# A change to a kernel

A Trainium2 kernel in Tile. Each change is traced through the code before it is run; then its result is given, and at the end why.

## The inputs

From the reference program:

~~~python
D_MODEL = 1024
BATCH = 1
SEQ = 512
DEPTH = 2
N_BRANCH = 4
BRANCH_W = 256
SGU_GROUPS = 4
SGU_GD = BRANCH_W // SGU_GROUPS
SGU_CHUNK = 128
ATT_HEADS = 4
ATT_HD = 64
IDX_HEADS = 8
IDX_HD = 64
TOPK_MAX = 256
QBLOCK = 128
ROPE_THETA = 10000.0
MLSTM_HEADS = 4
MLSTM_HD = 64
MLSTM_CHUNK = 128
CONV_WIDTH = 3
D_FF = 4 * D_MODEL
EPS = 1e-6
SPLIT_SIZES = (
    BRANCH_W, BRANCH_W,
    ATT_HEADS * ATT_HD, ATT_HEADS * ATT_HD, ATT_HEADS * ATT_HD,
    IDX_HEADS * IDX_HD, IDX_HD, IDX_HEADS,
    MLSTM_HEADS * MLSTM_HD, MLSTM_HEADS * MLSTM_HD, MLSTM_HEADS * MLSTM_HD, MLSTM_HEADS * MLSTM_HD,
    MLSTM_HEADS, MLSTM_HEADS,
    BRANCH_W, BRANCH_W, BRANCH_W,
    N_BRANCH * D_MODEL,
)
IN_W = sum(SPLIT_SIZES)
kernel_name = "hybrid_gated_parallel_mixers"
_drawn_inputs = setup_inputs
def setup_inputs(seed: int = 0) -> dict:
    key = jax.random.key(seed)
    ks = jax.random.split(key, 20)
    f32 = jnp.float32
    def nrm(k, shape, scale):
        return jax.random.normal(k, shape, f32) * scale
    def gain(k, shape):
        return 1.0 + 0.02 * jax.random.normal(k, shape, f32)
    f_bias = jnp.linspace(3.0, 6.0, MLSTM_HEADS, dtype=f32)[None, :] + 0.1 * jax.random.normal(ks[11], (DEPTH, MLSTM_HEADS), f32)
    return {
        "x": nrm(ks[0], (BATCH, SEQ, D_MODEL), 1.0),
        "ln_mix": gain(ks[1], (DEPTH, D_MODEL)),
        "w_in": nrm(ks[2], (DEPTH, D_MODEL, IN_W), D_MODEL ** -0.5),
        "sgu_norm": gain(ks[3], (DEPTH, BRANCH_W)),
        "sgu_w": nrm(ks[4], (DEPTH, SGU_GROUPS, SGU_CHUNK, SGU_CHUNK), SGU_CHUNK ** -0.5),
        "sgu_b": gain(ks[5], (DEPTH, SGU_GROUPS, SGU_CHUNK)),
        "q_norm": gain(ks[6], (DEPTH, ATT_HD)),
        "k_norm": gain(ks[7], (DEPTH, ATT_HD)),
        "kidx_norm": gain(ks[8], (DEPTH, IDX_HD)),
        "mlstm_i_bias": nrm(ks[10], (DEPTH, MLSTM_HEADS), 0.1),
        "mlstm_f_bias": f_bias,
        "mlstm_norm": gain(ks[12], (DEPTH, MLSTM_HEADS * MLSTM_HD)),
        "conv_w": nrm(ks[13], (DEPTH, CONV_WIDTH, BRANCH_W), CONV_WIDTH ** -0.5),
        "w_branch": nrm(ks[14], (DEPTH, N_BRANCH, BRANCH_W, D_MODEL), BRANCH_W ** -0.5),
        "w_out": nrm(ks[15], (DEPTH, D_MODEL, D_MODEL), D_MODEL ** -0.5),
        "ln_mlp": gain(ks[16], (DEPTH, D_MODEL)),
        "w_up": nrm(ks[17], (DEPTH, D_MODEL, D_FF), D_MODEL ** -0.5),
        "w_down": nrm(ks[18], (DEPTH, D_FF, D_MODEL), D_FF ** -0.5),
    }
def setup_inputs(seed=0):
    import zlib
    import numpy as np
    out = dict(_drawn_inputs(seed))
    spreads = {}
    factors = {'sgu_norm': 8.0,
     'sgu_b': 6.31,
     'q_norm': 8.0,
     'k_norm': 8.0,
     'kidx_norm': 6.444,
     'mlstm_i_bias': 8.0,
     'mlstm_norm': 7.934}
    for name, (base, spread) in spreads.items():
        noise = np.random.default_rng([zlib.crc32(name.encode()), seed]).standard_normal(out[name].shape)
        drawn = base * np.exp(spread * noise) if base else spread * noise
        out[name] = __import__('jax').numpy.asarray(drawn.astype(out[name].dtype))
    for name, factor in factors.items():
        out[name] = (out[name] * factor).astype(out[name].dtype)
    return out
~~~

## The kernel

This version passes the check below.

~~~python
from contextlib import ExitStack
import numpy as np
import concourse.bass as bass
import concourse.tile as tile
from concourse import mybir
F32 = mybir.dt.float32
F32R = mybir.dt.float32r
BF16 = mybir.dt.bfloat16
AF = mybir.ActivationFunctionType
ALU = mybir.AluOpType
AX = mybir.AxisListType
PSUM = bass.MemoryType.PSUM
P = 128
D = 1024
T = 512
NL = 2
KD = D // P
NC = T // P
FF = 4096
EPS = 1e-6
SENT = -3.4e38
NEG = -3.0e38
NWARM = 10
WB = (2, 3)
BIG = 1e30
COL = dict(a_u=0, a_v=256, b_q=512, b_k=768, b_v=1024, b_qi=1280, b_ki=1792, b_wi=1856,
           c_q=1864, c_k=2120, c_v=2376, c_o=2632, c_i=2888, c_f=2892, d_b=2896,
           d_c=3152, d_x=3408, g=3664)
G1 = list(range(COL["b_qi"], COL["b_qi"] + 512))
G2 = (list(range(COL["b_ki"], COL["b_ki"] + 72)) + list(range(COL["c_i"], COL["c_i"] + 8))
      + list(range(COL["b_q"], COL["b_q"] + 256)))
G3 = list(range(COL["b_k"], COL["b_k"] + 512))
G4 = list(range(COL["c_v"], COL["c_v"] + 512))
G5 = list(range(COL["a_v"], COL["a_v"] + 256))
GATE_ORDER = (0, 3, 2, 1)
def chunk_plan():
    plan = []
    def tok(cols, kk):
        for k in range(0, KD, kk):
            plan.append(("w_in", (k * P, (k + kk) * P), cols))
    def fm(c0):
        plan.append(("w_in", (0, D), list(range(c0, c0 + P))))
    tok(G1, 2)
    tok(G2, 2)
    tok(G3, 2)
    for n in ("c_q", "c_k"):
        fm(COL[n]); fm(COL[n] + P)
    tok(G4, 2)
    tok(G5, 4)
    fm(COL["a_u"]); fm(COL["a_u"] + P)
    for i in range(2):
        for n in ("d_c", "d_x", "d_b"):
            fm(COL[n] + i * P)
    for n in GATE_ORDER:
        for m in range(KD):
            g0 = COL["g"] + n * D + m * P
            plan.append(("gate", n, m, list(range(g0, g0 + P))))
    for m in range(KD):
        plan.append(("w_out", (0, D), list(range(m * P, m * P + P))))
    for hf in range(2):
        for j in range(16):
            f0 = hf * 2048 + j * P
            plan.append(("w_up", (0, D), list(range(f0, f0 + P))))
        for m in range(KD):
            for q in range(2):
                r0 = hf * 2048 + q * D
                plan.append(("w_down", (r0, r0 + D), list(range(m * P, m * P + P))))
    return plan
WCH = 10 * P
def chunk_shape(ch):
    if ch[0] == "gate":
        return 10, P
    return (ch[1][1] - ch[1][0]) // P, len(ch[2])
CO = {}
_o = 0
for _n, _w in (("ident", 128), ("tri", 128), ("negP", 128), ("bigP", 128), ("bigT", 128),
               ("cos", 256), ("sin", 256)):
    CO[_n] = (_o, _o + _w)
    _o += _w
NCONST = _o
LO = {}
_o = 0
for _n, _w in (("ln_mix", 8), ("ln_mlp", 8), ("sgu_norm", 2), ("mlstm_norm", 2), ("conv", 6),
               ("qn", 64), ("qn_s", 64), ("kn", 64), ("kn_s", 64), ("xn", 64), ("xn_s", 64),
               ("ib", 4), ("fb", 4)):
    LO[_n] = (_o, _o + _w)
    _o += _w
NLP = _o
class Paced:
    def __init__(self, tc, eng, at):
        self._tc, self._eng, self._at = tc, eng, at
        self._dep = mybir.DependencyInfo(mybir.DependencyClass.NoSync, mybir.DependencyReason.SCHED_ONLY)
    def __getattr__(self, name):
        f = getattr(self._eng, name)
        def call(*a, **k):
            r = f(*a, **k)
            if self._at["side"] and self._at["mm"] is not None:
                self._tc.add_manual_dep(ins_of(r), ins_of(self._at["mm"]).name, self._dep, reason="pace")
            return r
        return call
def ins_of(r):
    return getattr(r, "ins", r)
def trunk(tc, x_in, wall, consts, lps, sgus, out):
    nc = tc.nc
    at = dict(mm=None, side=False)
    V, S, G, T_ = (Paced(tc, e, at) for e in (nc.vector, nc.scalar, nc.gpsimd, nc.tensor))
    HP = tc.high_priority
    plan = chunk_plan()
    with ExitStack() as es:
        def pool(name, **kw):
            return es.enter_context(tc.tile_pool(name=name, bufs=1, **kw))
        cpool, hpool, wpool = pool("cpool"), pool("hpool"), pool("wpool")
        psum = pool("psum", space=PSUM)
        PSB = dict(mm=4, ms=4)
        def mmtile(name, tag="mm"):
            return psum.tile([P, 512], F32, name=name, tag=tag, bufs=PSB[tag])
        x_dram = [x_in] + [nc.dram_tensor(f"x_{l}_dram", (KD, P, T), F32, kind="Internal").ap()
                           for l in range(1, NL)]
        xs = [None]
        def open_x():
            xs[0] = ExitStack()
            xp = xs[0].enter_context(tc.tile_pool(name="xp", bufs=1, side="right"))
            return [xp.tile([P, T], F32, name=f"x{k}") for k in range(KD)]
        cst = cpool.tile([P, NCONST], F32, name="cst")
        x = open_x()
        lp0 = cpool.tile([P, NLP], F32, name="lp", tag="lp")
        nc.scalar.dma_start(lp0[:, 0:16], lps[0, :, 0:16])
        def load_x0(k):
            if k < 2:
                with HP():
                    nc.sync.dma_start(x[k], x_in[k])
            else:
                nc.sync.dma_start(x[k], x_in[k])
            if k == 1:
                nc.scalar.dma_start(cst, consts)
                nc.scalar.dma_start(lp0[:, 16:], lps[0, :, 16:])
        def co(n):
            return cst[:, CO[n][0]:CO[n][1]]
        ident, tri, bigP, bigT, negP = co("ident"), co("tri"), co("bigP"), co("bigT"), co("negP")
        cosT = co("cos").rearrange("p (c d) -> p c d", d=64)
        sinT = co("sin").rearrange("p (c d) -> p c d", d=64)
        ones = cpool.tile([P, 1], F32, name="ones")
        V.memset(ones, 1.0 / D)
        warm = hpool.tile([P, T], F32, name="warm", tag="acc").bitcast(BF16)[:, 0:T]
        V.memset(warm, 0.0)
        S.activation(warm[:, 0:1], ones, AF.Tanh)
        pw = mmtile("warm")
        for _ in range(NWARM):
            T_.matmul(pw, warm[:, 0:P], warm, start=True, stop=True)
        nhalf = cpool.tile([P, 64], F32, name="nhalf")
        G.memset(nhalf, -0.5)
        def rpow(out_, in_):
            n = in_.shape
            G.tensor_tensor(out_, in_, nhalf[0:n[0], 0:n[1]], ALU.pow)
        off = [0]
        pos = [0]
        def next_w():
            kk, n = chunk_shape(plan[pos[0] % len(plan)])
            pos[0] += 1
            L = kk * n
            raw = wpool.tile([P, WCH], F32, name="raw", tag="raw", bufs=WB[0])
            hi = wpool.tile([P, WCH], F32R, name="whi", tag="whi", bufs=WB[1])
            lo = wpool.tile([P, WCH], F32R, name="wlo", tag="wlo", bufs=WB[1])
            src = wall[off[0]:off[0] + P * L].rearrange("(p l) -> p l", l=L)
            off[0] += P * L
            with HP():
                nc.sync.dma_start(raw[:, :L], src)
                S.copy(hi[:, :L], raw[:, :L])
                V.tensor_sub(lo[:, :L], raw[:, :L], hi[:, :L].bitcast(F32))
            return (hi[:, :L].rearrange("p (k n) -> p k n", n=n),
                    lo[:, :L].rearrange("p (k n) -> p k n", n=n))
        def mm3(o, ah, al, bh, bl, start, stop):
            T_.matmul(o, ah, bh, start=start, stop=False)
            T_.matmul(o, ah, bl, start=False, stop=False)
            r = T_.matmul(o, al, bh, start=False, stop=stop)
            if not at["side"]:
                at["mm"] = r
        def pmm(o, a, b, start=True, stop=True):
            T_.matmul(o, a, b, start=start, stop=stop)
        def ptr(o, i):
            n = i.shape[0]
            T_.transpose(o, i, ident[0:n, 0:n])
        side = []
        def tick():
            at["side"] = True
            for g in list(side):
                if next(g, side) is side:
                    side.remove(g)
            at["side"] = False
        def flush():
            while side:
                tick()
        def fm_group(pt, w_h, w_l, bh, bl, k0=0, n=KD, first=True, last=True):
            for k in range(n):
                mm3(pt, w_h[:, k], w_l[:, k], bh[k0 + k], bl[k0 + k], first and k == 0, last and k == n - 1)
                if k == n // 2 - 1 or k == n - 1:
                    tick()
        def norm(x, gain, hh, hl, load=None):
            acc = hpool.tile([P, T], F32, name="acc", tag="acc")
            for k in range(KD):
                g = gain[:, k:k + 1]
                if load:
                    load(k)
                with HP():
                    S.activation(hh[k], x[k], AF.Identity, scale=g)
                    V.scalar_tensor_tensor(hl[k], x[k], g, hh[k].bitcast(F32), ALU.mult, ALU.subtract)
                    if k == 0:
                        S.activation(acc, x[k], AF.Square)
                    else:
                        sq = hpool.tile([P, T], F32, name="sq", tag="sq", bufs=2)
                        S.activation(sq, x[k], AF.Square)
                        V.tensor_add(acc, acc, sq)
            rs = hpool.tile([P, 4], F32, name="rs", tag="rs")
            t4 = hpool.tile([P, 4], F32, name="t4", tag="t4")
            rb = hpool.tile([P, T], F32, name="rb", tag="rb")
            def gen():
                yield
                yield
                pa = mmtile("pa", "ms")
                for c in range(NC):
                    pmm(pa[:, c:c + 1], acc[:, c * P:(c + 1) * P], ones)
                with HP():
                    V.tensor_scalar(t4, pa[:, 0:4], EPS, None, ALU.add)
                    rpow(rs, t4)
                yield
                pb = mmtile("pb", "ms")
                for c in range(NC):
                    pmm(pb[:, c * P:(c + 1) * P], rs[:, c:c + 1].to_broadcast([P, P]), ident)
                with HP():
                    S.copy(rb, pb)
            side.append(gen())
            return rs, rb
        def htiles():
            return ([hpool.tile([P, T], F32R, name=f"hh{k}", tag=f"hh{k}") for k in range(KD)],
                    [hpool.tile([P, T], F32R, name=f"hl{k}", tag=f"hl{k}") for k in range(KD)])
        for l in range(NL):
            lpt = lp0
            if l > 0:
                lpt = cpool.tile([P, NLP], F32, name="lp", tag="lp")
                nc.scalar.dma_start(lpt, lps[l])
            def lp(n):
                return lpt[:, LO[n][0]:LO[n][1]]
            hh, hl = htiles()
            rs, rb = norm(x, lp("ln_mix"), hh, hl, load_x0 if l == 0 else None)
            xs[0].close()
            with ExitStack() as em:
                x = mixer(tc, em, locals())
            hh, hl = htiles()
            _, rb = norm(x, lp("ln_mlp"), hh, hl)
            with tc.tile_pool(name="ap", bufs=1) as ap:
                for hf in range(2):
                    ah, al = [], []
                    def relu2(j, pt):
                        u = ap.tile([P, T], F32, name="u", tag="u", bufs=2)
                        a = ap.tile([P, T], F32, name="a", tag="a", bufs=2)
                        ah.append(ap.tile([P, T], F32R, name=f"ah{j}", tag=f"ah{j}"))
                        al.append(ap.tile([P, T], F32R, name=f"al{j}", tag=f"al{j}"))
                        with HP():
                            V.scalar_tensor_tensor(u, pt, 0.0, rb, ALU.max, ALU.mult)
                            S.activation(a, u, AF.Square)
                            S.copy(ah[j], a)
                            V.tensor_sub(al[j], a, ah[j].bitcast(F32))
                    for j in range(16):
                        w_h, w_l = next_w()
                        pt = mmtile("up")
                        fm_group(pt, w_h, w_l, hh, hl)
                        if hf == 0 and j == 0:
                            first = pt
                            continue
                        if hf == 0 and j == 1:
                            relu2(0, first)
                        relu2(j, pt)
                    for m in range(KD):
                        pt = mmtile("dn")
                        for q in range(2):
                            w_h, w_l = next_w()
                            fm_group(pt, w_h, w_l, ah, al, q * 8, 8, q == 0, q == 1)
                        with HP():
                            V.tensor_add(x[m], x[m], pt)
                            if hf == 1:
                                nc.sync.dma_start(out[m] if l == NL - 1 else x_dram[l + 1][m], x[m])
        xs[0].close()
def mixer(tc, em, env):
    nc = tc.nc
    HP = tc.high_priority
    (V, S, G, T_, l, mmtile, next_w, mm3, pmm, ptr, side, tick, flush, fm_group, rpow, lp, hh, hl, rs, rb, ident, tri, bigP, bigT, negP, cosT, sinT,
     sgus, open_x, x_dram) = (
        env[n] for n in ("V", "S", "G", "T_", "l", "mmtile", "next_w", "mm3", "pmm", "ptr", "side", "tick", "flush", "fm_group", "rpow", "lp", "hh", "hl", "rs", "rb",
                         "ident", "tri", "bigP", "bigT", "negP", "cosT", "sinT", "sgus",
                         "open_x", "x_dram"))
    yp = em.enter_context(tc.tile_pool(name="yp", bufs=1))
    def et(name):
        return yp.tile([P, T], F32, name=name, tag="e", bufs=8)
    def ytile(n):
        return (yp.tile([P, 2, T], F32R, name=f"yh{n}", tag="yh", bufs=3),
                yp.tile([P, 2, T], F32R, name=f"yl{n}", tag="yl", bufs=3))
    tscope = ExitStack()
    tp = tscope.enter_context(tc.tile_pool(name="tp", bufs=1))
    def tt(shape, name, bufs=1, tag=None):
        return tp.tile(shape, F32, name=name, tag=tag or name, bufs=bufs)
    def half(h):
        return slice((h % 2) * 64, (h % 2) * 64 + 64)
    def blk(c):
        return slice(c * P, (c + 1) * P)
    def wait(n):
        for _ in range(n):
            yield
    def tok_proj(n, kk, chunks, tags):
        pts = {c: mmtile("tk", tags[i]) for i, c in enumerate(chunks)}
        for k0 in range(0, KD, kk):
            w_h, w_l = next_w()
            for c in chunks:
                for k in range(kk):
                    mm3(pts[c][:, :n], hh[k0 + k][:, blk(c)], hl[k0 + k][:, blk(c)], w_h[:, k], w_l[:, k],
                        k0 + k == 0, k0 + k == KD - 1)
                if c % 2 == 1:
                    tick()
        return pts
    def fm_proj():
        w_h, w_l = next_w()
        pt = mmtile("fm")
        fm_group(pt, w_h, w_l, hh, hl)
        return pt
    def split_ps(hi, lo, src):
        S.copy(hi, src)
        V.tensor_sub(lo, src, hi.bitcast(F32))
    def hv(t):
        return t.rearrange("p (h d) -> p h d", d=64)
    def rot(out_, src, cos, sin, t, hi=False):
        def go():
            V.tensor_mul(out_, src, cos)
            V.tensor_mul(t[:, :, 0:32], src[:, :, 32:64], sin[:, :, 0:32])
            V.tensor_mul(t[:, :, 32:64], src[:, :, 0:32], sin[:, :, 32:64])
        if hi:
            with HP():
                go()
        else:
            go()
        V.tensor_add(out_, out_, t)
    MM4 = ["mm"] * 4
    MS4 = ["ms"] * 4
    pq = tok_proj(512, 2, [1, 2, 3], MM4)
    qr = {}
    for c in (1, 2, 3):
        qr[c], t = et(f"qr{c}"), et("qt")
        rot(hv(qr[c]), hv(pq[c]), cosT[:, c:c + 1].to_broadcast([P, 8, 64]),
            sinT[:, c:c + 1].to_broadcast([P, 8, 64]), hv(t), hi=True)
    psm = tok_proj(336, 2, range(4), MS4)
    sm = tt([P, 4, 80], "sm")
    qe = [et("qe0"), et("qe1")]
    for c in range(4):
        with HP():
            S.activation(sm[:, c], psm[c][:, 0:80], AF.Identity, scale=rs[:, c:c + 1])
            S.activation(qe[c // 2][:, (c % 2) * 256:(c % 2) * 256 + 256], psm[c][:, 80:336], AF.Identity,
                         scale=rs[:, c:c + 1])
    rsh = tt([P, 4], "rsh")
    V.tensor_scalar(rsh, rs, 0.5, None, ALU.mult)
    def table(n):
        t = et("tab")
        tv = t.rearrange("p (i c d) -> p i c d", i=2, d=64)
        G.tensor_tensor(tv[:, 0], cosT, lp(n + "n").unsqueeze(1).to_broadcast([P, 4, 64]), ALU.mult)
        G.tensor_tensor(tv[:, 1], sinT, lp(n + "n_s").unsqueeze(1).to_broadcast([P, 4, 64]), ALU.mult)
        return tv[:, 0], tv[:, 1]
    wx = tt([P, 4, 8], "wx")
    V.scalar_tensor_tensor(wx, sm[:, :, 64:72], 0.125 * 8 ** -0.5, rs.unsqueeze(2).to_broadcast([P, 4, 8]),
                           ALU.mult, ALU.mult)
    qiT = {}
    def rtile(name):
        return tp.tile([P, T], F32R, name=name, tag="ix", bufs=8)
    kiT = rtile("kiH"), rtile("kiL")
    def indexer_prep():
        ct, st = table("x")
        ki = sm[:, :, 0:64]
        mu = tt([P, 4], "mu")
        va = tt([P, 4], "va")
        V.tensor_reduce(mu, ki, AX.X, ALU.add)
        V.tensor_scalar(mu, mu, 1.0 / 64, None, ALU.mult)
        V.tensor_sub(ki, ki, mu.unsqueeze(2).to_broadcast([P, 4, 64]))
        t = et("kt1")
        t1, t2 = hv(t[:, 0:256]), hv(t[:, 256:512])
        V.tensor_mul(t1, ki, ki)
        V.tensor_reduce(va, t1, AX.X, ALU.add)
        V.tensor_scalar(va, va, 1.0 / 64, EPS, ALU.mult, ALU.add)
        rpow(va, va)
        rot(t1, ki, ct, st, t2)
        kid = et("kid")
        V.tensor_mul(kid.rearrange("p (c r d) -> p c r d", r=2, d=64),
                     t1.unsqueeze(2).to_broadcast([P, 4, 2, 64]),
                     va.unsqueeze(2).unsqueeze(3).to_broadcast([P, 4, 2, 64]))
        for c in (1, 2, 3):
            pk = mmtile("qiT", "ms")
            for j in range(4):
                ptr(pk[:, blk(j)], qr[c][:, blk(j)])
            qiT[c] = rtile("qiH"), rtile("qiL")
            split_ps(*qiT[c], pk)
            yield
        yield
        pk = mmtile("kiT", "ms")
        for c in range(4):
            ptr(pk[:, blk(c)], kid[:, blk(c)])
        split_ps(*kiT, pk)
        yield from wait(3)
    def indexer(b, sco):
        W = (b + 1) * P
        for h in range(8):
            pt = mmtile("ix", "ms")
            mm3(pt[:, :W], qiT[b][0][half(h), blk(h // 2)], qiT[b][1][half(h), blk(h // 2)],
                kiT[0][half(h), :W], kiT[1][half(h), :W], True, True)
            rel = tt([P, T], "rel", 3, "X")
            S.activation(rel[:, :W], pt[:, :W], AF.Relu)
            w = wx[:, b, h:h + 1]
            if h == 0:
                V.tensor_scalar(sco[:, :b * P], rel[:, :b * P], w, 0.0, ALU.mult, ALU.add)
                V.scalar_tensor_tensor(sco[:, b * P:], rel[:, b * P:W], w, negP, ALU.mult, ALU.add)
            else:
                V.scalar_tensor_tensor(sco, rel[:, :W], w, sco, ALU.mult, ALU.add)
            if h % 2 == 1:
                yield
    def top(sco, per):
        m8 = tt([P, 8], "m8", 3)
        for r in range(16):
            V.max(m8, sco)
            V.match_replace(sco, m8, sco, SENT)
            if r % per == per - 1:
                yield
        V.tensor_scalar(sco, sco, SENT, BIG, ALU.not_equal, ALU.mult)
    def attention(sel, yb):
        yt, Ls, pTs = {}, {}, {}
        def softmax(b, h):
            W = (b + 1) * P
            pt = mmtile("lg", "ms")
            j = h // 2
            mm3(pt[:, :W], qkT[0][half(h), j, blk(b)], qkT[1][half(h), j, blk(b)],
                qkT[0][half(h), 2 + j, :W], qkT[1][half(h), 2 + j, :W], True, True)
            L = rtile("L").bitcast(F32)
            mn = tt([P, 1], "mn", 2)
            se = tt([P, 1], "se", 4)
            V.tensor_tensor_reduce(L[:, :W], pt[:, :W], sel[b], 1.0, 3.4e38, ALU.add, ALU.min, mn)
            S.activation(L[:, :W], L[:, :W], AF.Exp, bias=mn, scale=-1.0, accum_out=se)
            V.reciprocal(se, se)
            Ls[b, h] = (L, se)
        def transp(b, h):
            W = (b + 1) * P
            pk = mmtile("pT", "ms")
            for s in range(b + 1):
                ptr(pk[:, blk(s)], Ls[b, h][0][:, blk(s)])
            pT = rtile("pT").bitcast(F32)
            S.copy(pT[:, :W], pk[:, :W])
            pTs[b, h] = pT
        def values(b, h):
            if h == 0:
                yt[b] = tt([P, 4, 64], "yt", 2)
            po = mmtile("av", "ms")
            for s in range(b + 1):
                pmm(po[:, 0:64], pTs[b, h][:, blk(s)], vt[:, s, h * 64:(h + 1) * 64], s == 0, s == b)
            V.tensor_scalar(yt[b][:, h], po[:, 0:64], Ls[b, h][1], None, ALU.mult)
        def out(b):
            pk = mmtile("yT", "ms")
            y2 = yt[b].rearrange("p h d -> p (h d)")
            for j in range(2):
                ptr(pk[:, blk(j)], y2[:, blk(j)])
            pv = pk[:, 0:256].rearrange("p (j t) -> p j t", j=2)
            yh, yl = yb[0][:, :, blk(b)], yb[1][:, :, blk(b)]
            S.copy(yh, pv)
            V.tensor_sub(yl, pv, yh.bitcast(F32))
        seq = [(b, h) for b in range(4) for h in range(4)]
        for i in range(len(seq) + 3):
            if i >= 3 and seq[i - 3][1] == 3:
                out(seq[i - 3][0])
            if 2 <= i < len(seq) + 2:
                values(*seq[i - 2])
            if 1 <= i < len(seq) + 1:
                transp(*seq[i - 1])
            if i < len(seq):
                softmax(*seq[i])
            yield
    lfs = []
    def forget_gates():
        s16 = [P, 4, 4]
        ip, fp, th, zz, z2, pl, lf, gc = (tt(s16, "c_" + n) for n in ("ip", "fp", "th", "zz", "z2", "pl", "lf", "gc"))
        V.tensor_add(ip, sm[:, :, 72:76], lp("ib").unsqueeze(1).to_broadcast(s16))
        V.tensor_add(fp, sm[:, :, 76:80], lp("fb").unsqueeze(1).to_broadcast(s16))
        S.activation(th, fp, AF.Tanh, scale=0.5)
        V.scalar_tensor_tensor(th, th, -1.0, th, ALU.mult, ALU.max)
        V.tensor_scalar(zz, th, 3.0, None, ALU.add)
        V.reciprocal(zz, zz)
        V.tensor_scalar(th, th, -1.0, 1.0, ALU.mult, ALU.add)
        V.tensor_mul(zz, zz, th)
        V.tensor_mul(z2, zz, zz)
        V.tensor_scalar(pl, z2, 1.0 / 17, None, ALU.mult)
        for d in (15, 13, 11, 9, 7, 5, 3):
            V.scalar_tensor_tensor(pl, pl, 1.0 / d, z2, ALU.add, ALU.mult)
        V.scalar_tensor_tensor(pl, pl, 1.0, zz, ALU.add, ALU.mult)
        V.tensor_scalar(fp, fp, 0.0, None, ALU.min)
        V.scalar_tensor_tensor(lf, pl, -2.0, fp, ALU.mult, ALU.add)
        lfs.extend((ip, lf, gc))
        yield
    def mlstm(yc):
        def finish(c, h2):
            pk = mmtile("hT", "ms")
            mn = lp("mlstm_norm")
            for j in range(2):
                ptr(pk[:, blk(j)], h2[:, blk(j)])
            for j in range(2):
                yh, yl = yc[0][:, j, blk(c)], yc[1][:, j, blk(c)]
                S.activation(yh, pk[:, blk(j)], AF.Identity, scale=mn[:, j:j + 1])
                V.scalar_tensor_tensor(yl, pk[:, blk(j)], mn[:, j:j + 1], yh.bitcast(F32), ALU.mult, ALU.subtract)
        ip, lf, gc = lfs
        pb = mmtile("bc", "ms")
        pmm(pb[:, 0:16], tri, lf.rearrange("p c h -> p (c h)"))
        V.tensor_sub(gc, ip, pb[:, 0:16].rearrange("p (c h) -> p c h", h=4))
        mst = tt([4, 5], "mst")
        V.memset(mst, 0.0)
        rows = {}
        def row_part(c):
            pr = mmtile("br", "ms")
            pmm(pr[0:4, 0:P], lf[:, c], tri)
            ptr(pr[0:4, P:2 * P], ip[:, c])
            br, gr, Gr, R = tt([4, P], "br"), tt([4, P], "gr"), tt([4, P], "Gr", 2), tt([4, 3, P], "R", 2)
            V.tensor_copy(br, pr[0:4, 0:P])
            V.tensor_sub(gr, pr[0:4, P:2 * P], br)
            V.tensor_tensor_scan(Gr, gr, gr, mst[:, c:c + 1], ALU.max, ALU.max)
            V.tensor_add(mst[:, c + 1:c + 2], br[:, P - 1:P], Gr[:, P - 1:P])
            V.tensor_scalar(R[:, 0], Gr, -1.0, mst[:, c:c + 1], ALU.mult, ALU.add)
            V.tensor_scalar(R[:, 1], gr, Gr[:, P - 1:P], None, ALU.subtract)
            V.scalar_tensor_tensor(R[:, 2], br, -1.0, Gr, ALU.mult, ALU.subtract)
            rows[c] = (Gr, R)
        yield
        row_part(0)
        yield from wait(4)
        Cp = None
        prev = None
        for c in range(4):
            Gr, R = rows[c]
            pe_ = mmtile("cols", "ms")
            for i in range(3):
                ptr(pe_[:, i * 4:i * 4 + 4], R[:, i])
            for h in range(4):
                pmm(pe_[half(h), 12 + h // 2:13 + h // 2], ident[0:4, h:h + 1].to_broadcast([4, 64]),
                    R[:, 0, P - 1:P])
            E3 = tt([P, 14], "E3", 2)
            S.activation(E3, pe_[:, 0:14], AF.Exp)
            pg = mmtile("Gb", "ms")
            for h in range(4):
                pmm(pg[:, blk(h)], ident[0:4, h:h + 1].to_broadcast([4, P]), Gr)
            X = tt([P, 4, P], "X", 3)
            for h in range(4):
                V.scalar_tensor_tensor(X[:, h], pg[:, blk(h)], gc[:, c, h:h + 1], bigT, ALU.subtract, ALU.max)
            S.activation(X, X, AF.Exp, scale=-1.0)
            yield from wait(2)
            for r in range(2):
                pS = mmtile("S", "ms")
                for i in range(2):
                    pmm(pS[:, blk(i)], ckT[half(r), i, blk(c)], cqT[half(r), i, blk(c)])
                V.tensor_mul(X[:, r::2], X[:, r::2], pS[:, 0:256].rearrange("p (h j) -> p h j", h=2))
            nd = tt([P, 4, 65], "nd", 2)
            if c > 0:
                for r in range(2):
                    pi = mmtile("inter", "ms")
                    for i in range(2):
                        pmm(pi[:, i * 65:(i + 1) * 65], cqT[half(r), i, blk(c)], Cp[half(r), i])
                    V.tensor_mul(nd[:, r::2], pi[:, 0:130].rearrange("p (h d) -> p h d", h=2),
                                 E3[:, r:4:2].unsqueeze(2).to_broadcast([P, 2, 65]))
            if c < 3:
                pk = mmtile("ktok", "ms")
                for j in range(2):
                    ptr(pk[:, blk(j)], ckT[:, j, blk(c)])
                kw = tt([P, 4, 64], "kw", 2, "kh")
                V.tensor_mul(kw, hv(pk[:, 0:256]), E3[:, 4:8].unsqueeze(2).to_broadcast([P, 4, 64]))
                row_part(c + 1)
            yield from wait(3)
            if prev is not None:
                finish(*prev)
            pn = mmtile("intra", "ms")
            for h in range(4):
                pmm(pn[:, h * 65:(h + 1) * 65], X[:, h], vaug[:, c, h])
            pnv = pn[:, 0:260].rearrange("p (h d) -> p h d", h=4)
            if c > 0:
                V.tensor_add(nd, nd, pnv)
            else:
                V.tensor_copy(nd, pnv)
            if c < 3:
                pu = mmtile("U", "ms")
                for h in range(4):
                    pmm(pu[half(h), (h // 2) * 65:(h // 2) * 65 + 65], kw[:, h], vaug[:, c, h])
                Cn = tt([P, 2, 65], "Cn", 2)
                if c == 0:
                    V.tensor_copy(Cn, pu[:, 0:130].rearrange("p (i d) -> p i d", i=2))
                else:
                    for i in range(2):
                        V.scalar_tensor_tensor(Cn[:, i], Cp[:, i], E3[:, 12 + i:13 + i],
                                               pu[:, i * 65:(i + 1) * 65], ALU.mult, ALU.add)
                Cp = Cn
            dn = tt([P, 4], "dn", 2)
            dv = nd[:, :, 64]
            V.scalar_tensor_tensor(dn, dv, -1.0, dv, ALU.mult, ALU.max)
            V.tensor_tensor(dn, dn, E3[:, 8:12], ALU.max)
            V.reciprocal(dn, dn)
            hc = tt([P, 4, 64], "hc", 2, "kh")
            V.tensor_mul(hc, nd[:, :, 0:64], dn.unsqueeze(2).to_broadcast([P, 4, 64]))
            S.activation(nd[:, :, 0:64], hc, AF.Square)
            V.tensor_reduce(dn, nd[:, :, 0:64], AX.X, ALU.add)
            V.tensor_scalar(dn, dn, 1.0 / 64, EPS, ALU.mult, ALU.add)
            rpow(dn, dn)
            V.tensor_scalar(dn, dn, 0.5, None, ALU.mult)
            V.tensor_mul(hc, hc, dn.unsqueeze(2).to_broadcast([P, 4, 64]))
            h2 = hc.rearrange("p h d -> p (h d)")
            V.scalar_tensor_tensor(h2, to[:, c], 1.0, h2, ALU.add, ALU.mult)
            prev = (c, h2)
            yield from wait(2)
        yield from wait(2)
        finish(*prev)
    sel = {0: bigP}
    def select():
        yield from indexer_prep()
        for b in (1, 2, 3):
            sel[b] = tt([P, (b + 1) * P], f"sco{b}")
            yield from indexer(b, sel[b])
            if b == 1:
                side.append(tops())
    def tops():
        for b, per in ((1, 2), (2, 1), (3, 1)):
            yield from top(sel[b], per)
    qkT = tp.tile([P, 4, T], F32R, name="qkH"), tp.tile([P, 4, T], F32R, name="qkL")
    def qk_prep(i, n, src):
        ssq = tt([P, 16], "ssq", 2)
        ct, st = table(n)
        for c2 in range(2):
            t = et("sqh")
            S.activation(t, src[c2], AF.Square)
            V.tensor_reduce(ssq[:, c2 * 8:c2 * 8 + 8], hv(t), AX.X, ALU.add)
        V.tensor_scalar(ssq, ssq, 1.0 / 64, EPS, ALU.mult, ALU.add)
        rpow(ssq, ssq)
        if i == 0:
            V.tensor_scalar(ssq, ssq, -0.125, None, ALU.mult)
        rots = []
        for c2 in range(2):
            r_, t = et("rr"), et("rt")
            for j in range(2):
                c = c2 * 2 + j
                s_ = slice(j * 256, j * 256 + 256)
                rot(hv(r_[:, s_]), hv(src[c2][:, s_]), ct[:, c:c + 1].to_broadcast([P, 4, 64]),
                    st[:, c:c + 1].to_broadcast([P, 4, 64]), hv(t[:, s_]))
            V.tensor_mul(hv(r_), hv(r_), ssq[:, c2 * 8:c2 * 8 + 8].unsqueeze(2).to_broadcast([P, 8, 64]))
            rots.append(r_)
        for _ in range(5):
            yield
        for c2, r_ in enumerate(rots):
            yield
            pk = mmtile("qkT", "ms")
            for j in range(4):
                ptr(pk[:, blk(j)], r_[:, blk(j)])
            for j in range(2):
                c = c2 * 2 + j
                o = (slice(None), slice(2 * i, 2 * i + 2), blk(c))
                split_ps(qkT[0][o], qkT[1][o], pk[:, j * 256:j * 256 + 256].rearrange("p (j t) -> p j t", j=2))
    side.append(forget_gates())
    side.append(select())
    side.append(qk_prep(0, "q", qe))
    kvp = tok_proj(512, 2, range(4), MM4)
    ke = [et("ke0"), et("ke1")]
    vt = tt([P, 4, 256], "vt")
    for c in range(4):
        with HP():
            S.activation(ke[c // 2][:, (c % 2) * 256:(c % 2) * 256 + 256], kvp[c][:, 0:256], AF.Identity,
                         scale=rs[:, c:c + 1])
            S.activation(vt[:, c], kvp[c][:, 256:512], AF.Identity, scale=rs[:, c:c + 1])
    side.append(qk_prep(1, "k", ke))
    cqT = tt([P, 2, T], "cqT")
    ckT = tt([P, 2, T], "ckT")
    for i in range(2):
        pt = fm_proj()
        with HP():
            V.tensor_mul(cqT[:, i], pt, rb)
    for i in range(2):
        pt = fm_proj()
        with HP():
            V.scalar_tensor_tensor(ckT[:, i], pt, 0.125, rb, ALU.mult, ALU.mult)
    pvo = tok_proj(512, 2, range(4), MM4)
    vaug = tt([P, 4, 4, 65], "vaug")
    to = tt([P, 4, 256], "to")
    G.memset(vaug[:, :, :, 64:65], 1.0)
    for c in range(4):
        with HP():
            S.activation(vaug[:, c, :, 0:64], hv(pvo[c][:, 0:256]), AF.Identity, scale=rs[:, c:c + 1])
            S.activation(to[:, c], pvo[c][:, 256:512], AF.Tanh, scale=rsh[:, c:c + 1])
    yc = ytile(2)
    side.append(mlstm(yc))
    def gelu2(v, sq):
        S.activation(sq, v, AF.Square)
        V.tensor_scalar(sq, sq, 0.044715, 1.0, ALU.mult, ALU.add)
        V.tensor_mul(sq, sq, v)
        S.activation(sq, sq, AF.Tanh, scale=float(np.sqrt(2 / np.pi)))
        V.scalar_tensor_tensor(v, sq, 1.0, v, ALU.add, ALU.mult)
    ya = ytile(0)
    pav = tok_proj(256, 4, range(4), MM4)
    v2 = [et("v20"), et("v21")]
    for c in range(4):
        with HP():
            S.activation(v2[c // 2][:, (c % 2) * 256:(c % 2) * 256 + 256], pav[c][:, :256], AF.Identity,
                         scale=rs[:, c:c + 1])
    vs = tt([P, 4], "vs")
    for c2 in range(2):
        t = et("gv")
        gelu2(v2[c2], t)
        for j in range(2):
            s_ = slice(j * 256, j * 256 + 256)
            c = c2 * 2 + j
            S.activation(t[:, s_], v2[c2][:, s_], AF.Square, accum_out=vs[:, c:c + 1])
    V.tensor_scalar(vs, vs, 1.0 / 1024, EPS, ALU.mult, ALU.add)
    rpow(vs, vs)
    for c in range(4):
        s_ = slice((c % 2) * 256, (c % 2) * 256 + 256)
        V.tensor_scalar(v2[c // 2][:, s_], v2[c // 2][:, s_], vs[:, c:c + 1], 0.5, ALU.mult, ALU.mult)
    wt = et("wt")
    bb = et("bb")
    nc.scalar.dma_start(wt, sgus[l, :, 0:512])
    nc.scalar.dma_start(bb[:, 0:256], sgus[l, :, 512:768])
    wtv = wt.rearrange("p (g t) -> p g t", g=4)
    G.tensor_tensor(wtv, wtv, tri.unsqueeze(1).to_broadcast([P, 4, P]), ALU.mult)
    gn = tt([P, 2], "gn")
    G.tensor_scalar(bb[:, 0:256], bb[:, 0:256], 0.5, None, ALU.mult)
    G.tensor_scalar(gn, lp("sgu_norm"), 0.5, None, ALU.mult)
    def sgu_mix(i, u2, t):
        yield
        pt = mmtile("mix", "ms")
        for c in range(4):
            for j in range(2):
                g = 2 * i + j
                o = (c % 2) * 256 + g * 64
                pmm(pt[half(j), blk(c)], v2[c // 2][:, o:o + 64], wtv[:, g])
        V.scalar_tensor_tensor(t.rearrange("p (c t) -> p c t", c=4), pt.rearrange("p (c t) -> p c t", c=4),
                               gn[:, i:i + 1], bb[:, i * P:i * P + P].unsqueeze(1).to_broadcast([P, 4, P]),
                               ALU.mult, ALU.add)
        V.tensor_mul(t, t, u2)
        S.copy(ya[0][:, i], t)
        V.tensor_sub(ya[1][:, i], t, ya[0][:, i].bitcast(F32))
    for i in range(2):
        pt = fm_proj()
        u2, t = et("u2"), et("gu")
        with HP():
            V.tensor_mul(u2, pt, rb)
        gelu2(u2, t)
        side.append(sgu_mix(i, u2, t))
    yd = ytile(3)
    cw = lp("conv")
    for i in range(2):
        dc, z, db, t = et("dc"), et("z"), et("db"), et("cv")
        for j, dst in enumerate((dc, z, db)):
            pt = fm_proj()
            with HP():
                V.tensor_mul(dst, pt, rb)
        V.tensor_mul(z, z, dc)
        V.tensor_scalar(t, z, cw[:, 4 + i:5 + i], None, ALU.mult)
        V.scalar_tensor_tensor(t[:, 1:], z[:, :T - 1], cw[:, 2 + i:3 + i], t[:, 1:], ALU.mult, ALU.add)
        V.scalar_tensor_tensor(t[:, 2:], z[:, :T - 2], cw[:, i:1 + i], t[:, 2:], ALU.mult, ALU.add)
        V.tensor_mul(t, t, db)
        S.copy(yd[0][:, i], t)
        V.tensor_sub(yd[1][:, i], t, yd[0][:, i].bitcast(F32))
    merged = []
    def gates(n, y, gi, last=None):
        yh, yl = y
        for m in range(KD):
            w_h, w_l = next_w()
            pg = mmtile("g")
            fm_group(pg, w_h, w_l, hh, hl)
            pp = mmtile("p")
            for k in range(2):
                mm3(pp, w_h[:, KD + k], w_l[:, KD + k], yh[:, k], yl[:, k], k == 0, k == 1)
            gs = yp.tile([P, T], F32, name="gs", tag="gs", bufs=2)
            if gi == 0:
                merged.append(et(f"mg{m}"))
            with HP():
                V.tensor_mul(gs, pg, rb)
                S.activation(gs, gs, AF.Tanh, scale=0.5)
                if gi == 0:
                    V.scalar_tensor_tensor(merged[m], gs, 1.0, pp, ALU.add, ALU.mult)
                else:
                    V.scalar_tensor_tensor(gs, gs, 1.0, pp, ALU.add, ALU.mult)
                    V.tensor_add(merged[m], merged[m], gs)
                if last:
                    mh, ml = last
                    S.activation(mh[m], merged[m], AF.Copy, scale=0.5)
                    V.scalar_tensor_tensor(ml[m], merged[m], 0.5, mh[m].bitcast(F32), ALU.mult, ALU.subtract)
    gates(0, ya, 0)
    yb = ytile(1)
    side.append(attention(sel, yb))
    gates(3, yd, 1)
    gates(2, yc, 2)
    flush()
    tscope.close()
    x = open_x()
    for k in range(KD):
        nc.sync.dma_start(x[k], x_dram[l][k])
    mp = em.enter_context(tc.tile_pool(name="mp", bufs=1))
    mh = [mp.tile([P, T], F32R, name=f"mh{m}") for m in range(KD)]
    ml = [mp.tile([P, T], F32R, name=f"ml{m}") for m in range(KD)]
    gates(1, yb, 3, (mh, ml))
    for m in range(KD):
        w_h, w_l = next_w()
        pt = mmtile("wo")
        for k in range(KD):
            mm3(pt, w_h[:, k], w_l[:, k], mh[k], ml[k], k == 0, k == KD - 1)
        with HP():
            V.tensor_add(x[m], x[m], pt)
    return x
def _consts():
    c = np.zeros((P, NCONST), np.float32)
    i = np.arange(P)
    def put(n, a):
        c[:, CO[n][0]:CO[n][1]] = a
    put("ident", np.eye(P))
    tri = i[:, None] <= i[None, :]
    put("tri", tri)
    put("negP", np.where(tri.T, 0.0, NEG))
    put("bigP", np.where(tri.T, 0.0, BIG))
    put("bigT", np.where(tri, 0.0, BIG))
    inv = np.float32(10000.0) ** (-np.arange(32, dtype=np.float32) * np.float32(2.0) / np.float32(64))
    ang = (np.arange(T, dtype=np.float32)[:, None] * inv[None, :].astype(np.float32)).astype(np.float32)
    co, si = np.cos(ang).astype(np.float32), np.sin(ang).astype(np.float32)
    cos = np.concatenate([co, co], 1).reshape(NC, P, 64).transpose(1, 0, 2)
    sin = np.concatenate([-si, si], 1).reshape(NC, P, 64).transpose(1, 0, 2)
    put("cos", cos.reshape(P, 256))
    put("sin", sin.reshape(P, 256))
    return c
def _pack(inp):
    a = {n: np.asarray(v) for n, v in inp.items()}
    plan = chunk_plan()
    parts = []
    for l in range(NL):
        for ch in plan:
            if ch[0] == "gate":
                _, n, m, cols = ch
                b = np.concatenate([a["w_in"][l][:, cols], a["w_branch"][l, n][:, m * P:(m + 1) * P]], 0)
            else:
                mat, (r0, r1), cols = ch
                b = a[mat][l][r0:r1][:, cols]
            parts.append(b.reshape(b.shape[0] // P, P, -1).transpose(1, 0, 2).reshape(-1))
    wall = np.concatenate(parts)
    lps = np.zeros((NL, P, NLP), np.float32)
    sgus = np.zeros((NL, P, 768), np.float32)
    def bc(v):
        return np.broadcast_to(v[None, :], (P, v.shape[0]))
    def sw(v):
        return np.concatenate([v[32:], v[:32]])
    for l in range(NL):
        def put(n, v):
            lps[l, :, LO[n][0]:LO[n][1]] = v
        put("ln_mix", a["ln_mix"][l].reshape(8, P).T)
        put("ln_mlp", a["ln_mlp"][l].reshape(8, P).T)
        put("sgu_norm", a["sgu_norm"][l].reshape(2, P).T)
        put("mlstm_norm", a["mlstm_norm"][l].reshape(2, P).T)
        put("conv", a["conv_w"][l].reshape(6, P).T)
        for n, s in (("qn", "q_norm"), ("kn", "k_norm"), ("xn", "kidx_norm")):
            put(n, bc(a[s][l]))
            put(n + "_s", bc(sw(a[s][l])))
        put("ib", bc(a["mlstm_i_bias"][l]))
        put("fb", bc(a["mlstm_f_bias"][l]))
        b = a["sgu_b"][l].reshape(2, 2, 1, P)
        b = np.broadcast_to(b, (2, 2, 64, P)).transpose(1, 2, 0, 3).reshape(P, 256)
        sgus[l, :, 0:512] = a["sgu_w"][l].transpose(2, 0, 1).reshape(P, 512)
        sgus[l, :, 512:768] = b
    xT = np.ascontiguousarray(a["x"].reshape(T, KD, P).transpose(1, 2, 0))
    return dict(x=xT, wall=wall, consts=_consts(), lps=lps, sgus=sgus)
def kernel(**inputs):
    import concourse.bacc as _bacc
    import concourse.tile as _tile
    from concourse import mybir as _mybir
    from concourse.bass_utils import run_bass_kernel_spmd as _run
    nc = _bacc.Bacc("TRN2", target_bir_lowering=False, num_devices=1)
    packed = _pack(inputs)
    arrays, args = {}, []
    for name in ("x", "wall", "consts", "lps", "sgus"):
        arr = np.ascontiguousarray(packed[name])
        arrays[f"in_{name}_dram"] = arr
        args.append(nc.dram_tensor(f"in_{name}_dram", arr.shape, _mybir.dt.from_np(arr.dtype),
                                   kind="ExternalInput").ap())
    args.append(nc.dram_tensor("out_0_dram", (KD, P, T), F32, kind="ExternalOutput").ap())
    with _tile.TileContext(nc) as tc:
        trunk(tc, *args)
    r = _run(nc, [arrays], core_ids=[0])
    o = np.asarray(r.results[0]["out_0_dram"])
    return np.ascontiguousarray(o.reshape(D, T).T).reshape(1, T, D)
~~~

## The check

Each version is built for the chip and then run in the instruction-level simulator with its race detector on. The run must end, and the outputs must be finite and agree with the reference within bounds. A version can fail by a data race, a semaphore race, a deadlock, NaN or inf, wrong values, a read of memory that it has not written, or a refusal by the build. The simulator fills memory that was never written with NaN and refuses most reads of bytes that still belong to an earlier tile. Tile gives a tile its slot at its first write; tiles of one tag take their slots in the order in which the code first writes them, while other ready work may be reordered; a deadlock over slots is found when the kernel is built.

## Change 1, to the kernel above

~~~diff
--- before.py
+++ after.py
@@ -22,6 +22,7 @@
 NEG = -3.0e38
 NWARM = 10
 WB = (2, 3)
+G1K = (1, 1, 2, 2, 2)
 BIG = 1e30
 COL = dict(a_u=0, a_v=256, b_q=512, b_k=768, b_v=1024, b_qi=1280, b_ki=1792, b_wi=1856,
            c_q=1864, c_k=2120, c_v=2376, c_o=2632, c_i=2888, c_f=2892, d_b=2896,
@@ -36,11 +37,12 @@
 def chunk_plan():
     plan = []
     def tok(cols, kk):
-        for k in range(0, KD, kk):
+        kks = kk if isinstance(kk, tuple) else (kk,) * (KD // kk)
+        for k, kk in zip(np.cumsum((0,) + kks), kks):
             plan.append(("w_in", (k * P, (k + kk) * P), cols))
     def fm(c0):
         plan.append(("w_in", (0, D), list(range(c0, c0 + P))))
-    tok(G1, 2)
+    tok(G1, G1K)
     tok(G2, 2)
     tok(G3, 2)
     for n in ("c_q", "c_k"):
@@ -122,18 +124,11 @@
             xp = xs[0].enter_context(tc.tile_pool(name="xp", bufs=1, side="right"))
             return [xp.tile([P, T], F32, name=f"x{k}") for k in range(KD)]
         cst = cpool.tile([P, NCONST], F32, name="cst")
-        x = open_x()
         lp0 = cpool.tile([P, NLP], F32, name="lp", tag="lp")
         nc.scalar.dma_start(lp0[:, 0:16], lps[0, :, 0:16])
-        def load_x0(k):
-            if k < 2:
-                with HP():
-                    nc.sync.dma_start(x[k], x_in[k])
-            else:
-                nc.sync.dma_start(x[k], x_in[k])
-            if k == 1:
-                nc.scalar.dma_start(cst, consts)
-                nc.scalar.dma_start(lp0[:, 16:], lps[0, :, 16:])
+        def load_consts():
+            nc.sync.dma_start(cst, consts)
+            nc.sync.dma_start(lp0[:, 16:], lps[0, :, 16:])
         def co(n):
             return cst[:, CO[n][0]:CO[n][1]]
         ident, tri, bigP, bigT, negP = co("ident"), co("tri"), co("bigP"), co("bigT"), co("negP")
@@ -154,11 +149,12 @@
             G.tensor_tensor(out_, in_, nhalf[0:n[0], 0:n[1]], ALU.pow)
         off = [0]
         pos = [0]
-        def next_w():
+        def next_w(raw=None):
             kk, n = chunk_shape(plan[pos[0] % len(plan)])
             pos[0] += 1
             L = kk * n
-            raw = wpool.tile([P, WCH], F32, name="raw", tag="raw", bufs=WB[0])
+            if raw is None:
+                raw = wpool.tile([P, WCH], F32, name="raw", tag="raw", bufs=WB[0])
             hi = wpool.tile([P, WCH], F32R, name="whi", tag="whi", bufs=WB[1])
             lo = wpool.tile([P, WCH], F32R, name="wlo", tag="wlo", bufs=WB[1])
             src = wall[off[0]:off[0] + P * L].rearrange("(p l) -> p l", l=L)
@@ -195,21 +191,23 @@
                 mm3(pt, w_h[:, k], w_l[:, k], bh[k0 + k], bl[k0 + k], first and k == 0, last and k == n - 1)
                 if k == n // 2 - 1 or k == n - 1:
                     tick()
-        def norm(x, gain, hh, hl, load=None):
-            acc = hpool.tile([P, T], F32, name="acc", tag="acc")
-            for k in range(KD):
+        def norm(x, gain, hh, hl, ks=range(KD), acc=None, sq_hp=True):
+            if acc is None:
+                acc = hpool.tile([P, T], F32, name="acc", tag="acc")
+            for k in ks:
                 g = gain[:, k:k + 1]
-                if load:
-                    load(k)
                 with HP():
                     S.activation(hh[k], x[k], AF.Identity, scale=g)
                     V.scalar_tensor_tensor(hl[k], x[k], g, hh[k].bitcast(F32), ALU.mult, ALU.subtract)
+                with HP(None if sq_hp else 0):
                     if k == 0:
                         S.activation(acc, x[k], AF.Square)
                     else:
                         sq = hpool.tile([P, T], F32, name="sq", tag="sq", bufs=2)
                         S.activation(sq, x[k], AF.Square)
                         V.tensor_add(acc, acc, sq)
+            return acc
+        def rstd(acc):
             rs = hpool.tile([P, 4], F32, name="rs", tag="rs")
             t4 = hpool.tile([P, 4], F32, name="t4", tag="t4")
             rb = hpool.tile([P, T], F32, name="rb", tag="rb")
@@ -241,12 +239,13 @@
             def lp(n):
                 return lpt[:, LO[n][0]:LO[n][1]]
             hh, hl = htiles()
-            rs, rb = norm(x, lp("ln_mix"), hh, hl, load_x0 if l == 0 else None)
-            xs[0].close()
+            if l > 0:
+                rs, rb = rstd(norm(x, lp("ln_mix"), hh, hl))
+                xs[0].close()
             with ExitStack() as em:
                 x = mixer(tc, em, locals())
             hh, hl = htiles()
-            _, rb = norm(x, lp("ln_mlp"), hh, hl)
+            _, rb = rstd(norm(x, lp("ln_mlp"), hh, hl))
             with tc.tile_pool(name="ap", bufs=1) as ap:
                 for hf in range(2):
                     ah, al = [], []
@@ -283,9 +282,9 @@
 def mixer(tc, em, env):
     nc = tc.nc
     HP = tc.high_priority
-    (V, S, G, T_, l, mmtile, next_w, mm3, pmm, ptr, side, tick, flush, fm_group, rpow, lp, hh, hl, rs, rb, ident, tri, bigP, bigT, negP, cosT, sinT,
+    (V, S, G, T_, norm, rstd, load_consts, x_in, l, mmtile, next_w, mm3, pmm, ptr, side, tick, flush, fm_group, rpow, lp, hh, hl, ident, tri, bigP, bigT, negP, cosT, sinT,
      sgus, open_x, x_dram) = (
-        env[n] for n in ("V", "S", "G", "T_", "l", "mmtile", "next_w", "mm3", "pmm", "ptr", "side", "tick", "flush", "fm_group", "rpow", "lp", "hh", "hl", "rs", "rb",
+        env[n] for n in ("V", "S", "G", "T_", "norm", "rstd", "load_consts", "x_in", "l", "mmtile", "next_w", "mm3", "pmm", "ptr", "side", "tick", "flush", "fm_group", "rpow", "lp", "hh", "hl",
                          "ident", "tri", "bigP", "bigT", "negP", "cosT", "sinT", "sgus",
                          "open_x", "x_dram"))
     yp = em.enter_context(tc.tile_pool(name="yp", bufs=1))
@@ -298,6 +297,10 @@
     tp = tscope.enter_context(tc.tile_pool(name="tp", bufs=1))
     def tt(shape, name, bufs=1, tag=None):
         return tp.tile(shape, F32, name=name, tag=tag or name, bufs=bufs)
+    if l > 0:
+        rs, rb = env["rs"], env["rb"]
+    def rtile(name):
+        return tp.tile([P, T], F32R, name=name, tag="ix", bufs=8)
     def half(h):
         return slice((h % 2) * 64, (h % 2) * 64 + 64)
     def blk(c):
@@ -305,10 +308,11 @@
     def wait(n):
         for _ in range(n):
             yield
-    def tok_proj(n, kk, chunks, tags):
+    def tok_proj(n, kk, chunks, tags, before=None):
         pts = {c: mmtile("tk", tags[i]) for i, c in enumerate(chunks)}
-        for k0 in range(0, KD, kk):
-            w_h, w_l = next_w()
+        kks = kk if isinstance(kk, tuple) else (kk,) * (KD // kk)
+        for k0, kk in zip(np.cumsum((0,) + kks), kks):
+            w_h, w_l = next_w(before(k0) if before else None)
             for c in chunks:
                 for k in range(kk):
                     mm3(pts[c][:, :n], hh[k0 + k][:, blk(c)], hl[k0 + k][:, blk(c)], w_h[:, k], w_l[:, k],
@@ -339,7 +343,21 @@
         V.tensor_add(out_, out_, t)
     MM4 = ["mm"] * 4
     MS4 = ["ms"] * 4
-    pq = tok_proj(512, 2, [1, 2, 3], MM4)
+    if l > 0:
+        pq = tok_proj(512, G1K, [1, 2, 3], MM4)
+    else:
+        x0, acc = [], []
+        def first_loads(k0):
+            ks = {0: (0, 1), 1: ()}.get(k0, (k0, k0 + 1))
+            for k in ks:
+                x0.append(rtile("x0").bitcast(F32))
+                with HP():
+                    nc.sync.dma_start(x0[k], x_in[k])
+                acc[:] = [norm(x0, lp("ln_mix"), hh, hl, (k,), *acc, sq_hp=False)]
+            return et("raw0") if k0 < 2 else None
+        pq = tok_proj(512, G1K, [1, 2, 3], MM4, first_loads)
+        load_consts()
+        rs, rb = rstd(acc[0])
     qr = {}
     for c in (1, 2, 3):
         qr[c], t = et(f"qr{c}"), et("qt")
@@ -365,8 +383,6 @@
     V.scalar_tensor_tensor(wx, sm[:, :, 64:72], 0.125 * 8 ** -0.5, rs.unsqueeze(2).to_broadcast([P, 4, 8]),
                            ALU.mult, ALU.mult)
     qiT = {}
-    def rtile(name):
-        return tp.tile([P, T], F32R, name=name, tag="ix", bufs=8)
     kiT = rtile("kiH"), rtile("kiL")
     def indexer_prep():
         ct, st = table("x")
~~~

### Trace

**Step 1. The diff, hunk by hunk.**
- `G1K = (1, 1, 2, 2, 2)`: new split of the G1 weight chunks.
- `chunk_plan.tok`: accepts a tuple and walks `np.cumsum`. G1 gives 5 chunks instead of 4.
- `trunk`: the early `open_x()` and `load_x0` go. `load_consts` puts `cst` and `lp0[:, 16:]` on the sync queue.
- `next_w(raw=None)`: the caller may supply the landing tile.
- `norm`: takes `ks`, `acc`, `sq_hp` and returns `acc`. Its tail becomes `rstd(acc)`, which allocates `rs`, `t4`, `rb` and appends the generator using two `ms` PSUM tiles.
- Layer loop: `norm`, `rstd` and `xs[0].close()` run before the mixer only for `l > 0`.
- `mixer` environment: adds `norm`, `rstd`, `load_consts`, `x_in` and drops `rs`, `rb`. `rtile` moves up.
- `tok_proj`: takes tuple splits and a `before` hook.
- First projection at l = 0: x goes into eight `ix` tiles, `raw0` into tag `e`; then come `load_consts()` and `rstd(acc[0])`.

**Step 2. Chunk arithmetic.** `np.cumsum((0, 1, 1, 2, 2, 2))` is 0, 1, 2, 4, 6, 8, and `zip` stops after five pairs: (0,1), (1,1), (2,2), (4,2), (6,2). Row ranges are 0-128, 128-256, 256-512, 512-768, 768-1024. `_pack` and `next_w` both follow the same plan, so offsets agree. G2 with kk = 2 gives (0,2), (2,2), (4,2), (6,2). Starts and the derived counts become numpy integers; their acceptance by slicing and `rearrange` is library code not printed.

**Step 3. Does `raw0` hold its chunk?** `et` gives [128, 512] F32. For k0 = 0 and 1, L = 1 * 512 = 512, so `raw[:, :L]` is exactly full. For k0 = 2, `et` is not used and `raw` of 1280 columns receives L = 1024. The size is right. Tag `e` has 8 slots and these are its first two tiles.

**Step 4. Are x tiles written before they are read?** `first_loads(0)` handles k = 0, 1; `first_loads(1)` handles none; 2, 4 and 6 handle pairs. Each `x0.append(rtile("x0").bitcast(F32))` is followed by `nc.sync.dma_start(x0[k], x_in[k])` before `norm(..., (k,), *acc, ...)`. The eight tiles fill the eight `ix` slots. The next first writer of that tag is `qiT`, whose slot frees once `x0[0]` has been read by its `hh`, `hl` and square instructions; none of those needs `qiT`. `hh[0]`, `hh[1]` exist before the k0 = 0 matmuls, and `hh[1]` again serves k0 = 1.

**Step 5. The accumulator.** The first call has `*acc` empty, so `acc is None` allocates the tile, and k = 0 writes it by `AF.Square`. Later calls pass it back and add. `acc` shares its tag with `warm`, whose readers are the warm matmuls; those depend on nothing later. `HP(None if sq_hp else 0)` uses a signature that is not printed.

**Step 6. Removed names.** At l = 0 `xs[0]` is still `None`, and the close is skipped. The mixer calls `open_x()` after `tscope.close()`, setting both `xs[0]` and `x`. `env["rs"]` is looked up only for `l > 0`. `ident`, `tri` and the cosine table are written by `load_consts()` before their first mixer reader, `rot`; `ones` comes from a memset. That order holds.

**Step 7. When does the moved `rstd` generator run at l = 0?** Before, it was in `side` ahead of the G1 projection, whose chunks `[1, 2, 3]` sit on `mm` banks and tick at c = 1 and c = 3. It then finished inside G1 while every `ms` bank was free. Now `rs, rb = rstd(acc[0])` comes after `pq = tok_proj(512, G1K, ...)`, whose ticks found `side` empty. No `tick` lies between that line and `psm = tok_proj(336, 2, range(4), MS4)`; the `rot` loop contains none. So all its stages run inside the G2 projection.

**Step 8. Ticks of the G2 projection by hand.** `MS4 = ["ms"] * 4` and `PSB = dict(mm=4, ms=4)`: the tag has four banks.
- k0 = 0, c = 0, 1: `psm[0]`, `psm[1]` first written, slots 1 and 2. Tick 1 reaches the first `yield`.
- k0 = 0, c = 2, 3: `psm[2]`, `psm[3]` first written, slots 3 and 4. Tick 2 reaches the second `yield`.
- k0 = 2, c = 0, 1, then tick 3: `pa = mmtile("pa", "ms")` and `pmm(pa[:, c:c + 1], acc[...], ones)`. This is the fifth first write on a four-slot tag.
- Tick 4: `pb`, the sixth.

**Step 9. Can a `psm` bank be released before `pa` is written?** The readers of `psm[c]` are `S.activation(sm[:, c], psm[c][:, 0:80], AF.Identity, scale=rs[:, c:c + 1])` and its companion into `qe`, also scaled by `rs`. Release of any of the four needs these. `rs` is written only by `rpow(rs, t4)`, `t4` only from `pa[:, 0:4]`, and `pa` needs one of the four banks. The loop is pa -> slot -> psm activation -> rs -> t4 -> pa. Besides that, `psm[0]` still has accumulations at k0 = 4 and 6 outstanding.

**Step 10. Could reordering save it?** Tiles of one tag take first writes in code order, so `pa` cannot overtake `psm[0..3]`. High priority on `V.tensor_scalar(t4, ...)` affects ready work only, and it is not ready. The four `mm` banks are another tag and cannot be lent. Could the 8 PSUM banks stretch? 4 + 4 uses all of them.

**Step 11. Layer 1.** There `rstd(norm(...))` precedes the mixer, so ticks 3 and 4 of G1 produce `rs` and `rb` while `ms` is free. With five chunks G1 has 10 ticks, more than enough. The cycle belongs to l = 0 only, but that layer always comes first.

**Step 12. Weighing.** The slot cycle is present on every schedule and is met when the build assigns slots, before any simulated instruction. The numpy integers and the argument to `high_priority` are the only earlier possibilities, and no printed line shows either refused. The forecast is a deadlock over the `ms` PSUM slots, between `pa` and the four `psm` tiles.

Verdict before the run: it deadlocks (chance of passing: 3 in 100).

### Result

The version deadlocked.

~~~text
DeadlockException: Deadlock detected!
Tile lp_6489 (needed by I-6490, InstDMACopy from kernel.py::238) is waiting for a slot of tag 'lp' (without tag= or offset=, a tile's tag is its name) of pool 'cpool' (bufs=1); all of that tag's slots are held by lp_68.
Tile pa_345 (needed by I-346, InstMatmult from kernel.py::98) is waiting for a slot of tag 'ms' of pool 'psum' (bufs=4); all of that tag's slots are held by tk_293, tk_294, tk_295, tk_296.
Tile fm_742 (needed by I-743, InstMatmult from kernel.py::98) is waiting for a slot of tag 'mm' of pool 'psum' (bufs=4); all of that tag's slots are held by tk_449, tk_450, tk_451, tk_452.
Tile whi_962 (needed by I-965, InstTensorCopy from kernel.py::98) is waiting for a slot of tag 'whi' (without tag= or offset=, a tile's tag is its name) of pool 'wpool' (bufs=3); all of that tag's slots are held by whi_737, whi_831, whi_893.
Tile raw_1119 (needed by I-1122, InstDMACopy from kernel.py::163) is waiting for a slot of tag 'raw' (without tag= or offset=, a tile's tag is its name) of pool 'wpool' (bufs=2); all of that tag's slots are held by raw_1053, raw_961.
If the tiles on a line above must be live at the same time, raise bufs= for their tag or give some of them another tag.
  line 895, in kernel: with _tile.TileContext(nc) as tc:
~~~

## Trying a fix

Steps 7 to 9 found it: pa_345 waits for tag 'ms', whose four slots tk_293 to tk_296 are the psm tiles. The repair must write pa and pb before psm; draining side right after rstd(acc[0]) does so and keeps the early projection.

~~~diff
--- before.py
+++ after.py
@@ -359,4 +359,5 @@
         load_consts()
         rs, rb = rstd(acc[0])
+        flush()
     qr = {}
     for c in (1, 2, 3):
~~~

side holds only the rstd generator there, so flush() emits pa and pb on empty ms slots. Then psm[0] and psm[1] take the other two, psm[2] follows the t4 read of pa, and psm[3] the copy of pb into rb. None of those reads needs psm. pb needs ident, which load_consts() already writes. The e and ix counts look sound; a fault hidden behind the deadlock is the remaining risk. Chance of passing: 90 in 100.

The patched version passed the check.

The run confirms that the slot cycle at layer 0 is gone and that the outputs agree; the patched version was not run on a chip. The patch cures the fault and keeps the early projection. "The repair must write pa and pb before psm" is too strong: a slot for `pa` is enough. In the patched version `psm[2]` and `psm[3]` take the slots of `pa` and `pb`.

## Why change 1 failed

A tile whose value is needed to drain all holders of its tag must itself get a slot. That rests on the stated check: each tag has a fixed number of slots, first written in code order. Before the change, `norm` queued the generator ahead of the mixer, so `pa` and `pb` took their `ms` slots in the code of G1, ahead of `psm`.

On a chip. The build stops while the instructions are being ordered, so no program exists and nothing reaches a chip.

The trace in hindsight. Steps 7 to 9 decided it, and they hold. The doubts left open in steps 2 and 5, numpy integers and the argument of `HP(None if sq_hp else 0)`, rested on code not printed. The failing build went on to scheduling without refusing either, and the patched version, which keeps both, passed. It also keeps the `x0` tiles and `raw0`, which agrees with steps 3 and 4. One word of step 4 is wrong: `hh[1]` does not serve "again" at k0 = 1, since the chunk at k0 = 0 has kk = 1 and its matmuls read only `hh[0]`.

To carry over. When a generator that produces a value is queued later, count its ticks against the tiles already holding its PSUM tag. If those tiles can be drained only with that value, the generator's own tile must still have a slot.
